# A change to a kernel

A Trainium2 kernel in Tile. Each change is traced through the code before it is run; then its result is given, and at the end why.

## The inputs

From the reference program:

~~~python
D_MODEL = 4096
BATCH = 1
SEQ = 256
DEPTH = 1
GRID_W = 64
CTX_LEN = 256
EXPAND = 2
MIX_W = EXPAND * D_MODEL
LRU_W = MIX_W // 2
POOL_W = MIX_W - LRU_W
LRU_HEADS = 16
LRU_HEAD_DIM = LRU_W // LRU_HEADS
CONV_W = 4
CONV_LEFT = 1
LRU_C = 8.0
POOL_WINDOWS = (2, 4, 8, 16)
POOL_GROUPS = len(POOL_WINDOWS)
POOL_GROUP_DIM = POOL_W // POOL_GROUPS
EPS = 1e-6
kernel_name = 'hybrid_rglru_pool_dit_block'
_drawn_inputs = setup_inputs
def setup_inputs(seed: int = 0) -> dict:
    key = jax.random.key(seed)
    ks = jax.random.split(key, 20)
    D = D_MODEL
    f32 = jnp.float32
    x = jax.random.normal(ks[0], (BATCH, SEQ, D), f32)
    c = jax.random.normal(ks[1], (BATCH, D), f32)
    ctx = jax.random.normal(ks[2], (BATCH, CTX_LEN, D), f32)
    c_ctx = jax.random.normal(ks[3], (D,), f32)
    w_ada = jax.random.normal(ks[4], (DEPTH, D, 3 * D), f32) * (0.5 * D ** -0.5)
    b_ada = 0.01 * jax.random.normal(ks[5], (DEPTH, 3 * D), f32)
    g_norm = 1.0 + 0.05 * jax.random.normal(ks[6], (DEPTH, D), f32)
    w_in = jax.random.normal(ks[7], (DEPTH, D, 2 * MIX_W), f32) * D ** -0.5
    conv_w = jax.random.normal(ks[8], (DEPTH, CONV_W, LRU_W), f32) * CONV_W ** -0.5
    conv_b = 0.01 * jax.random.normal(ks[9], (DEPTH, LRU_W), f32)
    a_target = jax.random.uniform(ks[10], (DEPTH, 2, LRU_W), f32, minval=0.9, maxval=0.999) ** (1.0 / LRU_C)
    lru_lambda = jnp.log(a_target) - jnp.log1p(-a_target)
    w_rgate = jax.random.normal(ks[11], (DEPTH, 2, LRU_HEADS, LRU_HEAD_DIM, LRU_HEAD_DIM), f32) * LRU_HEAD_DIM ** -0.5
    b_rgate = 0.01 * jax.random.normal(ks[12], (DEPTH, 2, LRU_W), f32)
    w_igate = jax.random.normal(ks[13], (DEPTH, 2, LRU_HEADS, LRU_HEAD_DIM, LRU_HEAD_DIM), f32) * LRU_HEAD_DIM ** -0.5
    b_igate = 0.01 * jax.random.normal(ks[14], (DEPTH, 2, LRU_W), f32)
    w_pool = jax.random.normal(ks[15], (DEPTH, POOL_GROUPS, POOL_GROUP_DIM, POOL_GROUP_DIM), f32) * POOL_GROUP_DIM ** -0.5
    b_pool = 0.01 * jax.random.normal(ks[16], (DEPTH, POOL_W), f32)
    pool_scale = 1.0 + 0.1 * jax.random.normal(ks[17], (DEPTH, POOL_W), f32)
    w_out = jax.random.normal(ks[18], (DEPTH, MIX_W, D), f32) * MIX_W ** -0.5
    g_final = 1.0 + 0.05 * jax.random.normal(ks[19], (D,), f32)
    return {'x': x, 'c': c, 'ctx': ctx, 'c_ctx': c_ctx, 'w_ada': w_ada, 'b_ada': b_ada,
            'g_norm': g_norm, 'w_in': w_in, 'conv_w': conv_w, 'conv_b': conv_b,
            'lru_lambda': lru_lambda, 'w_rgate': w_rgate, 'b_rgate': b_rgate,
            'w_igate': w_igate, 'b_igate': b_igate, 'w_pool': w_pool, 'b_pool': b_pool,
            'pool_scale': pool_scale, 'w_out': w_out, 'g_final': g_final}
def setup_inputs(seed=0):
    import zlib
    import numpy as np
    out = dict(_drawn_inputs(seed))
    spreads = {}
    factors = {'b_ada': 2.9,
     'g_norm': 2.701,
     'conv_b': 4.109,
     'b_rgate': 64.0,
     'b_igate': 64.0,
     'b_pool': 8.0,
     'pool_scale': 4.641}
    for name, (base, spread) in spreads.items():
        noise = np.random.default_rng([zlib.crc32(name.encode()), seed]).standard_normal(out[name].shape)
        drawn = base * np.exp(spread * noise) if base else spread * noise
        out[name] = __import__('jax').numpy.asarray(drawn.astype(out[name].dtype))
    for name, factor in factors.items():
        out[name] = (out[name] * factor).astype(out[name].dtype)
    return out
~~~

## The kernel

This version passes the check below.

~~~python
from contextlib import ExitStack
import concourse.bass as bass
import concourse.tile as tile
from concourse import bass_utils, mybir
from concourse._compat import with_exitstack
F32 = mybir.dt.float32
F32R = mybir.dt.float32r
AF = mybir.ActivationFunctionType
ALU = mybir.AluOpType
ADD, SUB, MUL = ALU.add, ALU.subtract, ALU.mult
P = 128
D = 4096
KT = D // P
T = 256
T2 = 2 * T
HEADS = 16
KEEP = 8
DELAY = 8
GATE3 = (0.06, 0.68)
GATE_FROM, GATE_END = 0.9, 0.99
SPILL_Y = 10
EPS = 1e-6
POOL_ADDS = 3
EARLY = 4
NPREP = 3
LAGS = (0, 2, 5, 7, 10)
LRU_SPAN = 90
RAWB, HIB, LOB = 6, 4, 3
LOOK = 4
LOOK_A = 2
X_STEP = 4
SHARES = (16, 4, 12, 4, 0, 0, 0, 0, 0, 0, 0, 0)
CHUNKS = (2, 2, 4, 4, 4, 4, 4, 4, 4)
W = 1024
_VEC = {}
_n = 0
for _name, _cnt in (("b_ada", 96), ("g_norm", 32), ("conv_w", 128), ("conv_b", 32),
                    ("lam", 64), ("b_r", 64), ("b_i", 64), ("b_pool", 32),
                    ("pool_scale", 32), ("g_final", 32)):
    _VEC[_name] = (_n, _cnt)
    _n += _cnt
NVEC = _n
def spread(main, side, lo=0.0, hi=1.0):
    out, done, n = [], 0, len(main)
    a, b = lo * n, hi * n
    for i, m in enumerate(main):
        out.append(m)
        want = min(len(side), max(0, int((i + 1 - a) / (b - a) * len(side) + 1e-9)))
        while done < want:
            out.append(side[done])
            done += 1
    return out + side[done:]
@with_exitstack
def block_kernel(ctx, tc, xc, cvec, vecs, consts, w_ss, w_gate, w_xa, w_lat, w_pool, w_rec, w_out, out):
    nc = tc.nc
    act, dve, pe = nc.scalar, nc.vector, nc.tensor
    cpool = ctx.enter_context(tc.tile_pool(name="consts", bufs=1))
    spool = ctx.enter_context(tc.tile_pool(name="slots", bufs=61))
    tpool = ctx.enter_context(tc.tile_pool(name="temps", bufs=14))
    dram = ctx.enter_context(tc.tile_pool(name="spill", bufs=1, space=bass.MemoryType.DRAM))
    rawp = ctx.enter_context(tc.tile_pool(name="raw", bufs=RAWB))
    hip = ctx.enter_context(tc.tile_pool(name="hi", bufs=HIB))
    lop = ctx.enter_context(tc.tile_pool(name="lo", bufs=LOB))
    ps_mm = ctx.enter_context(tc.tile_pool(name="ps_mm", bufs=4, space=bass.MemoryType.PSUM))
    ps_2 = ctx.enter_context(tc.tile_pool(name="ps_2", bufs=2, space=bass.MemoryType.PSUM))
    def slot(name, dt=F32):
        return spool.tile([P, 512], dt, name=name, tag="s")
    def temp(name, dt=F32):
        return tpool.tile([P, 512], dt, name=name, tag="t")
    def mm_tile():
        return ps_mm.tile([P, 512], F32, name="mm", tag="mm")
    def wide_tile():
        return ps_2.tile([P, 1024], F32, name="wide", tag="wide")
    def load_raw(src):
        t = rawp.tile([P, W], F32, name="raw", tag="raw")
        nc.sync.dma_start(out=t, in_=src)
        return t
    def load_w(src, eng=None):
        raw = load_raw(src)
        hi = hip.tile([P, W], F32R, name="hi", tag="hi")
        act.copy(out=hi, in_=raw)
        lo = lop.tile([P, W], F32R, name="lo", tag="lo")
        (eng or dve).tensor_tensor(out=lo, in0=raw, in1=hi.bitcast(F32), op=SUB)
        return hi, lo
    def run(events):
        queues = {}
        for kind, look in (("w", LOOK), ("a", LOOK_A)):
            queues[kind] = [[e for e in events if e[0] == kind], [], 0, look]
        for e in events:
            if e[0] == "s":
                e[1]()
                continue
            for kind in ("w", "a"):
                q = queues[kind]
                q[2] += e[0] == kind
                while len(q[1]) < min(len(q[0]), q[2] + q[3]):
                    n = q[0][len(q[1])]
                    q[1].append(load_w(n[1], n[3]) if kind == "w" else load_raw(n[1]))
            q = queues[e[0]]
            r, q[1][q[2] - 1] = q[1][q[2] - 1], None
            e[2](r)
    def W_(src, f, eng=None):
        return ("w", src, f, eng)
    def A_(src, f):
        return ("a", src, f)
    def S_(f):
        return ("s", f)
    def split(hi, lo, src):
        act.copy(out=hi, in_=src)
        dve.tensor_tensor(out=lo, in0=src, in1=hi.bitcast(F32), op=SUB)
    cst = cpool.tile([P, 276], F32, name="cst")
    nc.sync.dma_start(out=cst, in_=consts)
    ident = cst[:, 0:4]
    sel = cst[:, 4:20].rearrange("p (v m) -> p v m", v=4)
    inv_cnt = cst[:, 20:276].rearrange("p (g t) -> p g t", g=4)
    sc = temp("sc")[:, 0:2 * KT].rearrange("p (k v) -> p k v", v=2)
    nc.sync.dma_start(out=sc, in_=cvec)
    vec = cpool.tile([P, NVEC], F32, name="vec")
    ones = cpool.tile([P, P], F32, name="ones")
    nc.gpsimd.memset(ones, 1.0)
    def vcol(name, i):
        o = _VEC[name][0] + i
        return vec[:, o:o + 1]
    def vrange(name, a, b):
        o = _VEC[name][0]
        return vec[:, o + a:o + b]
    sig = temp("sig")[:, 0:2 * KT].rearrange("p (k v) -> p k v", v=2)
    act.activation(out=sig, in_=sc, func=AF.Sigmoid)
    sc6 = cpool.tile([P, KT, 6], F32, name="sc6")
    nc.gpsimd.memset(sc6, 0.0)
    dve.tensor_tensor(out=sc6[:, :, 2:4], in0=sc, in1=sig, op=MUL)
    act.activation(out=sig, in_=sig, func=AF.Sqrt)
    def rstd_of(ps, r, v, s):
        dve.tensor_scalar(out=v, in0=ps, scalar1=1.0 / D, scalar2=EPS, op0=MUL, op1=ADD)
        act.activation(out=s, in_=v, func=AF.Sqrt)
        dve.reciprocal(out=r, in_=s)
        dve.tensor_tensor(out=v, in0=v, in1=r, op=MUL)
        dve.tensor_tensor(out=v, in0=v, in1=r, op=MUL)
        dve.scalar_tensor_tensor(out=r, in0=v, scalar=-3.0, in1=r, op0=ADD, op1=MUL)
    colA = cpool.tile([P, KT, 2], F32, name="colA")
    colB = cpool.tile([P, KT, 2], F32, name="colB")
    gate = cpool.tile([P, KT], F32, name="gate")
    b1, gn, gf = vrange("b_ada", 32, 64), vrange("g_norm", 0, 32), vrange("g_final", 0, 32)
    NC = len(CHUNKS)
    chunk_kt, ss_base, xa_base = [], [0], [0]
    k0 = 0
    for n in CHUNKS:
        chunk_kt.append((k0, n))
        k0 += n
        ss_base.append(ss_base[-1] + n * 8)
        xa_base.append(xa_base[-1] + n * 4)
    def take_rows(rows_ps, nv, width):
        rb = temp("rows")
        act.copy(out=rb[0:nv, :width], in_=rows_ps[0:nv, :width])
        return rb
    def to_cols(rb, nv, width, dst):
        cols = mm_tile()
        nb = width // P
        for b in range(nb):
            pe.matmul(out=cols[:, nv * b:nv * b + nv], lhsT=rb[0:nv, b * P:(b + 1) * P], rhs=ident[0:nv, 0:nv],
                      start=True, stop=True)
        dst(cols[:, 0:nv * nb].rearrange("p (b v) -> p b v", v=nv))
    def finish_mod(c, shift, scale):
        k0, n = chunk_kt[c]
        def b3(ap):
            return ap.unsqueeze(2).broadcast_to([P, n, 2])
        A, B = colA[:, k0:k0 + n, :], colB[:, k0:k0 + n, :]
        dve.tensor_tensor(out=B, in0=shift, in1=b3(vrange("b_ada", k0, k0 + n)), op=ADD)
        dve.tensor_tensor(out=A, in0=scale, in1=b3(b1[:, k0:k0 + n]), op=ADD)
        dve.tensor_tensor(out=A, in0=A, in1=b3(gn[:, k0:k0 + n]), op=MUL)
    def accumulate(raw, j, width, k, accs, nv, part, fins, first, last):
        seg = raw[:, j * width:(j + 1) * width]
        for v in range(nv):
            s = sc6[:, k, 2 + v:3 + v]
            if first:
                dve.tensor_scalar(out=accs[v][:, :width], in0=seg, scalar1=s, scalar2=None, op0=MUL)
            elif not last:
                dve.scalar_tensor_tensor(out=accs[v][:, :width], in0=seg, scalar=s, in1=accs[v][:, :width],
                                         op0=MUL, op1=ADD)
            else:
                for h in range(width // part):
                    fin = temp("fin")
                    cut = slice(h * part, (h + 1) * part)
                    dve.scalar_tensor_tensor(out=fin[:, :part], in0=seg[:, cut], scalar=s, in1=accs[v][:, cut],
                                             op0=MUL, op1=ADD)
                    fins[h, v] = fin
    def ada_units(c):
        k0, n = chunk_kt[c]
        part = n * P
        width = 2 * part
        per = W // width
        nt = KT // per
        shared = [i for i in range(nt) if (i + 1) * SHARES[c] // nt > i * SHARES[c] // nt]
        own = [i for i in range(nt) if i not in shared]
        total = len(shared) * per * 2 + (4 if own else 0)
        st = {"n": 0}
        def product(lhsT, rhs):
            if st["n"] == 0:
                st["rows"] = mm_tile()
            pe.matmul(out=st["rows"][0:4, :part], lhsT=lhsT, rhs=rhs, start=(st["n"] == 0), stop=(st["n"] == total - 1))
            st["n"] += 1
        def unit(i):
            def f(raw):
                for j in range(per):
                    k = i * per + j
                    if i in shared:
                        for h in range(2):
                            o = j * width + h * part
                            product(sc6[:, k, 2 - 2 * h:6 - 2 * h], raw[:, o:o + part])
                        continue
                    first = i == own[0] and j == 0
                    if first:
                        st["accs"] = [wide_tile(), wide_tile()]
                        st["fin"] = {}
                    accumulate(raw, j, width, k, st["accs"], 2, part, st["fin"], first, i == own[-1] and j == per - 1)
            return A_(w_ss[ss_base[c] + i], f)
        def rows():
            for m in range(4 if own else 0):
                product(sel[:, m, :], st["fin"][m // 2, m % 2][:, :part])
            st["rb"] = take_rows(st["rows"], 4, part)
        def cols():
            to_cols(st["rb"], 4, part, lambda cols: finish_mod(c, cols[:, :, 0:2], cols[:, :, 2:4]))
        return [unit(i) for i in range(nt)], S_(rows), S_(cols)
    def gate_units(grp):
        st = {}
        def unit(k):
            def f(raw):
                if k == 0:
                    st["accs"] = [wide_tile()]
                    st["fin"] = {}
                accumulate(raw, 0, W, k, st["accs"], 1, 512, st["fin"], k == 0, k == KT - 1)
            return A_(w_gate[grp, k], f)
        def rows():
            r = mm_tile()
            for h in range(2):
                pe.matmul(out=r[0:2, :], lhsT=sel[:, h, 0:2], rhs=st["fin"][h, 0], start=(h == 0), stop=(h == 1))
            st["rb"] = take_rows(r, 2, 512)
        def cols():
            o = grp * 8
            def dst(cols):
                g = gate[:, o:o + 8].rearrange("p (h b) -> p b h", h=2)
                bias = vrange("b_ada", 64 + o, 64 + o + 8).rearrange("p (h b) -> p b h", h=2)
                dve.tensor_tensor(out=g, in0=cols, in1=bias, op=ADD)
            to_cols(st["rb"], 2, 512, dst)
        return [unit(k) for k in range(KT)], S_(rows), S_(cols)
    hT = [None] * KT
    hc = [None] * KT
    def prep_h(k):
        def f():
            x = xt[k]
            if k >= CHUNKS[0]:
                dve.tensor_tensor(out=x, in0=x, in1=rstd, op=MUL)
            for v in range(2):
                xs = x[:, v * T:(v + 1) * T]
                act.activation(out=xs, in_=xs, func=AF.Identity, scale=colA[:, k, v:v + 1], bias=colB[:, k, v:v + 1])
            hi, lo = temp("hhi", F32R), temp("hlo", F32R)
            split(hi, lo, x)
            hc[k] = (hi, lo)
        return S_(f)
    def keep_h(k):
        def f():
            hi, lo = hc[k]
            t = slot("hT", F32R)
            act.copy(out=t[:, 0:T], in_=hi.bitcast(F32)[:, 0:T])
            act.copy(out=t[:, T:T2], in_=lo.bitcast(F32)[:, 0:T])
            hT[k] = t
            hc[k] = None
        return S_(f)
    acc = [None] * 32
    xa_sp = [None] * (2 * KEEP) + [dram.tile([P, 512], F32, name=f"xa_sp{o}") for o in range(2 * KEEP, 32)]
    ya_sp = [dram.tile([P, 512], F32, name=f"ya_sp{h}") for h in range(HEADS)]
    def xa_units(c):
        k0, n = chunk_kt[c]
        per = W // n // P
        def unit(i):
            def f(w):
                hi, lo = (t.rearrange("p (k m) -> p k m", k=n) for t in w)
                for j in range(per):
                    o = i * per + j
                    ps = mm_tile()
                    for k in range(n):
                        a, b = hc[k0 + k]
                        wh, wl = hi[:, k, j * P:(j + 1) * P], lo[:, k, j * P:(j + 1) * P]
                        pe.matmul(out=ps, lhsT=wh, rhs=a, start=(k == 0), stop=False)
                        pe.matmul(out=ps, lhsT=wh, rhs=b, start=False, stop=False)
                        pe.matmul(out=ps, lhsT=wl, rhs=a, start=False, stop=(k == n - 1))
                    if c == 0:
                        acc[o] = slot("acc")
                        act.copy(out=acc[o], in_=ps)
                    elif c < NC - 1 and o % 4 < POOL_ADDS:
                        part = temp("part")
                        act.copy(out=part, in_=ps)
                        nc.gpsimd.tensor_tensor(out=acc[o], in0=acc[o], in1=part, op=ADD)
                    else:
                        dve.tensor_tensor(out=acc[o], in0=ps, in1=acc[o], op=ADD)
                    if c == NC - 1 and o >= 2 * KEEP:
                        nc.sync.dma_start(out=xa_sp[o], in_=acc[o])
                        acc[o] = None
            return W_(w_xa[xa_base[c] + i], f, nc.gpsimd)
        return [unit(i) for i in range(32 // per)]
    s_neg = cpool.tile([P, 64], F32, name="s_neg")
    s_half = cpool.tile([P, 64], F32, name="s_half")
    def softplus():
        lam = vrange("lam", 0, 64)
        wk = temp("spw")
        neg, ab, sp, sn, q, q2, p = (wk[:, i * 64:(i + 1) * 64] for i in range(7))
        dve.tensor_scalar(out=neg, in0=lam, scalar1=-1.0, scalar2=None, op0=MUL)
        dve.tensor_tensor(out=ab, in0=lam, in1=neg, op=ALU.max)
        act.activation(out=sp, in_=ab, func=AF.Sigmoid)
        act.activation(out=sn, in_=ab, func=AF.Sigmoid, scale=-1.0)
        dve.scalar_tensor_tensor(out=q, in0=sp, scalar=2.0, in1=sn, op0=MUL, op1=ADD)
        dve.reciprocal(out=q, in_=q)
        dve.tensor_tensor(out=q, in0=q, in1=sn, op=MUL)
        dve.tensor_tensor(out=q2, in0=q, in1=q, op=MUL)
        dve.tensor_scalar(out=p, in0=q2, scalar1=2.0 / 19, scalar2=2.0 / 17, op0=MUL, op1=ADD)
        for m in (15, 13, 11, 9, 7, 5, 3, 1):
            dve.tensor_tensor(out=p, in0=p, in1=q2, op=MUL)
            dve.tensor_scalar(out=p, in0=p, scalar1=2.0 / m, scalar2=None, op0=ADD)
        dve.tensor_tensor(out=p, in0=p, in1=q, op=MUL)
        dve.tensor_scalar(out=neg, in0=neg, scalar1=0.0, scalar2=None, op0=ALU.max)
        dve.tensor_tensor(out=p, in0=p, in1=neg, op=ADD)
        dve.tensor_scalar(out=s_neg, in0=p, scalar1=-8.0, scalar2=None, op0=MUL)
        dve.tensor_scalar(out=s_half, in0=p, scalar1=4.0, scalar2=None, op0=MUL)
    ada = [ada_units(c) for c in range(NC)] + [([],)]
    xt = []
    first = ada[0][0] + list(ada[0][1:])
    def first_unit():
        e = first.pop(0)
        if e[0] == "s":
            e[1]()
        else:
            e[2](load_raw(e[1]))
    for k in range(KT):
        t = slot("x")
        nc.sync.dma_start(out=t, in_=xc[k])
        xt.append(t)
        if k == 0:
            ssq = temp("ssq")
            act.activation(out=ssq, in_=t, func=AF.Square)
        else:
            sq = temp("sq")
            act.activation(out=sq, in_=t, func=AF.Square)
            dve.tensor_tensor(out=ssq, in0=ssq, in1=sq, op=ADD)
        if k == 1:
            nc.sync.dma_start(out=vec, in_=vecs)
            dve.tensor_scalar(out=b1, in0=b1, scalar1=1.0, scalar2=None, op0=ADD)
            dve.tensor_scalar(out=gn, in0=gn, scalar1=-0.5, scalar2=None, op0=MUL)
            dve.tensor_scalar(out=gf, in0=gf, scalar1=-0.5, scalar2=None, op0=MUL)
        if k % X_STEP == X_STEP - 1 and len(first) > 2:
            first_unit()
    stat = mm_tile()
    pe.matmul(out=stat, lhsT=ones, rhs=ssq, start=True, stop=True)
    rstd = slot("rstd")
    rstd_of(stat, rstd, temp("v"), temp("s"))
    for k in range(CHUNKS[0]):
        dve.tensor_tensor(out=xt[k], in0=xt[k], in1=rstd, op=MUL)
    while first:
        first_unit()
    events = [prep_h(k) for k in range(CHUNKS[0])]
    early = 0
    for c in range(NC):
        main = xa_units(c)
        if c + 1 < NC:
            k1, n1 = chunk_kt[c + 1]
            preps = [prep_h(k) for k in range(k1, k1 + n1)]
            au, ar, ac = ada[c + 1]
            au = au[early:]
            nxt = ada[c + 2][0]
            cut = len(nxt) // EARLY
            lag = [nxt[cut * LAGS[i] // 10:cut * LAGS[i + 1] // 10] for i in range(4)]
            keeps = [keep_h(k) for k in range(chunk_kt[c][0], k1)]
            events += spread(main, au + lag[0] + [ar] + lag[1] + [ac] + lag[2] + preps[:NPREP] + lag[3]) + keeps + preps[NPREP:]
            early = cut
        else:
            events += main + [keep_h(k) for k in range(chunk_kt[c][0], KT)]
        if c == 1:
            events.append(S_(softplus))
    def lru_pieces(h):
        st = {}
        def conv(j):
            def f():
                if j == 0:
                    st["u"], st["hi"], st["lo"], st["ya"] = [], [], [], slot("ya")
                ct = 2 * h + j
                x = acc[ct]
                if x is None:
                    x = slot("xa")
                    nc.sync.dma_start(out=x, in_=xa_sp[ct])
                u = temp("u")
                act.activation(out=u, in_=x, func=AF.Identity, scale=vcol("conv_w", 32 + ct), bias=vcol("conv_b", ct))
                x3 = x.rearrange("p (s t) -> p s t", s=2)
                u3 = u.rearrange("p (s t) -> p s t", s=2)
                for tap, dst, src in ((0, slice(1, T), slice(0, T - 1)),
                                      (2, slice(0, T - 1), slice(1, T)),
                                      (3, slice(0, T - 2), slice(2, T))):
                    dve.scalar_tensor_tensor(out=u3[:, :, dst], in0=x3[:, :, src], scalar=vcol("conv_w", tap * 32 + ct),
                                             in1=u3[:, :, dst], op0=MUL, op1=ADD)
                hi, lo = temp("uhi", F32R), temp("ulo", F32R)
                split(hi, lo, u)
                st["u"].append(u)
                st["hi"].append(hi)
                st["lo"].append(lo)
            return S_(f)
        def gates(d):
            def f(w):
                wh, wl = (t.rearrange("p (g k m) -> p g k m", g=2, k=2) for t in w)
                st["ps"] = []
                for jo in range(2):
                    ps = wide_tile()
                    m = slice(jo * P, (jo + 1) * P)
                    for g in range(2):
                        o = ps[:, g * 512:(g + 1) * 512]
                        for k in range(2):
                            pe.matmul(out=o, lhsT=wh[:, g, k, m], rhs=st["hi"][k], start=(k == 0), stop=False)
                            pe.matmul(out=o, lhsT=wh[:, g, k, m], rhs=st["lo"][k], start=False, stop=False)
                            pe.matmul(out=o, lhsT=wl[:, g, k, m], rhs=st["hi"][k], start=False, stop=(k == 1))
                    st["ps"].append(ps)
            return W_(w_rec[h, d], f)
        def sigm(d, jo):
            def f():
                if jo == 0:
                    st["r"], st["i"], st["t"] = [], [], []
                ps = st["ps"][jo]
                col = d * 32 + 2 * h + jo
                r, i = temp("r"), temp("i")
                act.activation(out=r, in_=ps[:, 0:512], func=AF.Sigmoid, bias=vcol("b_r", col))
                act.activation(out=i, in_=ps[:, 512:1024], func=AF.Sigmoid, bias=vcol("b_i", col))
                dve.tensor_tensor(out=i, in0=i, in1=st["u"][jo], op=MUL)
                st["r"].append(r)
                st["i"].append(i)
            return S_(f)
        def expo(d):
            def f():
                for jo in range(2):
                    col = d * 32 + 2 * h + jo
                    t, r = temp("t"), st["r"][jo]
                    st["t"].append(t)
                    act.activation(out=t, in_=r, func=AF.Tanh, scale=s_half[:, col:col + 1])
                for jo in range(2):
                    col = d * 32 + 2 * h + jo
                    r = st["r"][jo]
                    act.activation(out=r, in_=r, func=AF.Exp, scale=s_neg[:, col:col + 1])
            return S_(f)
        def root(d):
            def f():
                for t in st["t"]:
                    act.activation(out=t, in_=t, func=AF.Sqrt)
            return S_(f)
        def scan(d, jo):
            def f():
                a, b, y = st["r"][jo], st["i"][jo], st["t"][jo]
                dst = st["ya"][:, jo * T:(jo + 1) * T]
                dve.scalar_tensor_tensor(out=y, in0=a, scalar=1.0, in1=y, op0=ADD, op1=MUL)
                dve.tensor_tensor(out=b, in0=b, in1=y, op=MUL)
                if d == 0:
                    dve.tensor_tensor_scan(out=y[:, T:T2], data0=a[:, T:T2], data1=b[:, T:T2], initial=0.0,
                                           op0=MUL, op1=ADD)
                    dve.tensor_tensor_scan(out=dst, data0=a[:, 0:T], data1=b[:, 0:T],
                                           initial=y[:, T2 - 1:T2], op0=MUL, op1=ADD)
                else:
                    dve.tensor_tensor_scan(out=y[:, ::-1], data0=a[:, ::-1], data1=b[:, ::-1], initial=0.0,
                                           op0=MUL, op1=ADD)
                    dve.tensor_tensor(out=dst, in0=dst, in1=y[:, 0:T], op=ADD)
                    if jo == 1:
                        nc.sync.dma_start(out=ya_sp[h], in_=st["ya"])
            return S_(f)
        def post(d):
            return [sigm(d, 0), sigm(d, 1), expo(d), root(d), scan(d, 0), scan(d, 1)]
        return [conv(0), conv(1)], [gates(0)] + post(0) + [gates(1)], post(1)
    def fold(ps, dst):
        tmp = temp("fold")
        act.copy(out=tmp[:, 0:T], in_=ps[:, T:T2])
        a, b = ps[:, 0:T], tmp[:, 0:T]
        if len(dst.shape) == 3:
            a = a.rearrange("p (r t) -> p r t", r=4)
            b = b.rearrange("p (r t) -> p r t", r=4)
        dve.tensor_tensor(out=dst, in0=a, in1=b, op=ADD)
    def block_units(srcs, rhs, evac):
        st = {}
        ng = len(srcs)
        def unit(i):
            def f(w):
                if i == 0:
                    st["ps"] = [mm_tile(), mm_tile()]
                hi, lo = (t.rearrange("p (k m) -> p k m", k=4) for t in w)
                for j in range(2):
                    ps = st["ps"][j]
                    for k in range(4):
                        a = rhs[4 * i + k]
                        first = i == 0 and k == 0
                        last = i == ng - 1 and k == 3
                        m = slice(j * P, (j + 1) * P)
                        pe.matmul(out=ps, lhsT=hi[:, k, m], rhs=a, start=first, stop=False)
                        pe.matmul(out=ps[:, 0:T], lhsT=lo[:, k, m], rhs=a[:, 0:T], start=False, stop=last)
                    if i == ng - 1:
                        evac(j, ps)
            return W_(srcs[i], f)
        return [unit(i) for i in range(ng)]
    yb = [None] * 16
    ya = [None] * 16
    pads = []
    def make_pads():
        for i in range(2):
            p = slot("pad")[:, 0:320].rearrange("p (r t) -> p r t", r=4)
            nc.gpsimd.memset(p, 0.0)
            pads.append(p)
    def pool_units(g):
        units = []
        z = [None] * 8
        win = 2 << g
        def evac_x(ct):
            def f(j, ps):
                pad = pads[j]
                mid = pad[:, :, 8:72]
                fold(ps, mid)
                cur, n, step = pad, 80, 1
                while step < win:
                    nxt = slot("pl")[:, 0:320].rearrange("p (r t) -> p r t", r=4)
                    n -= step
                    dve.tensor_tensor(out=nxt[:, :, 0:n], in0=cur[:, :, 0:n], in1=cur[:, :, step:step + n], op=ADD)
                    cur = nxt
                    step *= 2
                zf = slot("zf")[:, 0:T].rearrange("p (r t) -> p r t", r=4)
                o = 8 - win // 2
                cnt = inv_cnt[:, g:g + 1, :].broadcast_to([P, 4, 64])
                dve.tensor_tensor(out=zf, in0=cur[:, :, o:o + 64], in1=cnt, op=MUL)
                dve.tensor_tensor(out=zf, in0=zf, in1=mid, op=SUB)
                zz = slot("z", F32R)
                split(zz[:, 0:T], zz[:, T:T2], zf.rearrange("p r t -> p (r t)"))
                z[ct + j] = zz
            return f
        def evac_y(blk):
            def f(j, ps):
                ct = g * 8 + blk * 2 + j
                if j == 0:
                    yb[ct // 2] = slot("yb")
                dst = yb[ct // 2][:, j * T:(j + 1) * T]
                fold(ps, dst)
                dve.tensor_scalar(out=dst, in0=dst, scalar1=vcol("b_pool", ct), scalar2=vcol("pool_scale", ct),
                                  op0=ADD, op1=MUL)
            return f
        for blk in range(4):
            units += block_units([w_lat[g * 4 + blk, i] for i in range(8)], hT, evac_x(2 * blk))
        prods = []
        for blk in range(4):
            prods += block_units([w_pool[g, blk, i] for i in range(2)], z, evac_y(blk))
        return units, prods
    def gated_units(base, ymix, spilled):
        units = []
        def evac(blk):
            def f(j, ps):
                if j == 0 and spilled is not None:
                    ymix[blk] = slot("ya2") if blk < 12 else temp("ya3")
                    nc.sync.dma_start(out=ymix[blk], in_=spilled[blk])
                v, s = temp("gv"), temp("gs")
                fold(ps, v[:, 0:T])
                act.activation(out=s[:, 0:T], in_=v[:, 0:T], func=AF.Sigmoid)
                dst = ymix[blk][:, j * T:(j + 1) * T]
                dve.tensor_tensor(out=v[:, 0:T], in0=v[:, 0:T], in1=s[:, 0:T], op=MUL)
                dve.tensor_tensor(out=dst, in0=dst, in1=v[:, 0:T], op=MUL)
            return f
        for blk in range(16):
            units += block_units([w_lat[base + blk, i] for i in range(8)], hT, evac(blk))
        return units
    main, late = [], []
    for g in range(4):
        units, prods = pool_units(g)
        main += units[:DELAY] + late + units[DELAY:]
        late = prods
    units = gated_units(16, yb, None)
    main += units[:DELAY] + late + units[DELAY:] + gated_units(32, ya, ya_sp)
    rec = []
    prev = []
    for h in range(HEADS):
        conv, mid, post = lru_pieces(h)
        rec += conv + prev + mid
        prev = post
    rec += prev
    events.append(S_(make_pads))
    events += rec[:2]
    both = spread(main, rec[2:], 0.0, LRU_SPAN / 100)
    gu, gr, gc = gate_units(0)
    both = spread(both, gu, GATE_FROM, GATE_END)
    events += both[:-4] + [gr] + both[-4:-1] + [gc] + both[-1:]
    mix = [None] * 64
    def make_mix(n):
        def f():
            src = (yb + ya)[n]
            for j in range(2):
                t = slot("mix", F32R) if n < 30 else temp("mix2", F32R)
                split(t[:, 0:T], t[:, T:T2], src[:, j * T:(j + 1) * T])
                mix[2 * n + j] = t
        return S_(f)
    sums = {}
    ys = []
    y_sp = [dram.tile([P, 512], F32, name=f"y_sp{b}") for b in range(SPILL_Y)]
    def out_evac(blk):
        def f(j, ps):
            ct = 2 * blk + j
            if j == 0:
                xr = temp("xr")
                nc.sync.dma_start(out=xr.rearrange("p (k t) -> p k t", k=2),
                                  in_=xc[ct:ct + 2, :, 0:T].rearrange("k p t -> p k t"))
                ys.append(xr)
            y = ys[blk][:, j * T:(j + 1) * T]
            v = temp("ov")[:, 0:T]
            fold(ps, v)
            dve.scalar_tensor_tensor(out=y, in0=v, scalar=gate[:, ct:ct + 1], in1=y, op0=MUL, op1=ADD)
            if ct == 0:
                sums["s"] = temp("ssum")[:, 0:T]
                act.activation(out=sums["s"], in_=y, func=AF.Square)
            else:
                act.activation(out=v, in_=y, func=AF.Square)
                if ct < 30:
                    dve.tensor_tensor(out=sums["s"], in0=sums["s"], in1=v, op=ADD)
                else:
                    sums[ct] = v
            act.activation(out=y, in_=y, func=AF.Identity, scale=gf[:, ct:ct + 1])
            if j == 1 and blk < SPILL_Y:
                nc.sync.dma_start(out=y_sp[blk], in_=ys[blk])
        return f
    def warm_sqrt():
        t = temp("warm")[:, 0:1]
        act.activation(out=t, in_=ones[:, 0:1], func=AF.Sqrt)
    events += [make_mix(n) for n in range(4)] + [S_(warm_sqrt)]
    main = [block_units([w_out[blk, i] for i in range(16)], mix, out_evac(blk)) for blk in range(16)]
    pair = [u for two in zip(main[0], main[1]) for u in two]
    main = spread(pair, [make_mix(n) for n in range(4, 32)], 0.0, 28 / 32) + [u for m in main[2:] for u in m]
    side, held = [], []
    for grp in range(1, 4):
        gu, gr, gc = gate_units(grp)
        side += gu[:2] + held[:1] + gu[2:4] + held[1:] + gu[4:]
        held = [gr, gc]
    side += held
    events += spread(main, side, GATE3[0], GATE3[1])
    run(events)
    for blk in range(SPILL_Y):
        ys[blk] = slot("y")
        nc.sync.dma_start(out=ys[blk], in_=y_sp[blk])
    stat = mm_tile()
    for i, part in enumerate((sums["s"], sums[30], sums[31])):
        pe.matmul(out=stat[:, 0:T], lhsT=ones, rhs=part, start=(i == 0), stop=(i == 2))
    rf = temp("rf")[:, 0:T]
    rstd_of(stat[:, 0:T], rf, temp("v")[:, 0:T], temp("s")[:, 0:T])
    for blk in range(16):
        y = ys[blk].rearrange("p (k t) -> p k t", k=2)
        dve.tensor_tensor(out=y, in0=y, in1=rf.unsqueeze(1).broadcast_to([P, 2, T]), op=MUL)
        nc.sync.dma_start(out=out[2 * blk:2 * blk + 2].rearrange("k p t -> p k t"), in_=y)
def _cols(v):
    import numpy as np
    return np.ascontiguousarray(np.asarray(v).reshape(-1, P).T)
def _tiles(w, kt, cols):
    import numpy as np
    k, n = w.shape
    return w.reshape(k // (kt * P), kt, P, n // cols, cols).transpose(3, 0, 2, 1, 4)
def layout(i):
    import numpy as np
    a = {k: np.asarray(v) for k, v in i.items()}
    x, ctx = a["x"][0], a["ctx"][0]
    xc = np.concatenate([x.T.reshape(KT, P, T), ctx.T.reshape(KT, P, T)], axis=2)
    cvec = np.stack([_cols(a["c"][0]), _cols(a["c_ctx"])], axis=2)
    vecs = np.concatenate([_cols(a["b_ada"][0]), _cols(a["g_norm"][0]), _cols(a["conv_w"][0]), _cols(a["conv_b"][0]),
                           _cols(a["lru_lambda"][0]), _cols(a["b_rgate"][0]), _cols(a["b_igate"][0]),
                           _cols(a["b_pool"][0]), _cols(a["pool_scale"][0]), _cols(a["g_final"])], axis=1)
    consts = np.zeros((P, 276), np.float32)
    for v in range(4):
        consts[v, v] = 1.0
        consts[:, 4 + 5 * v] = 1.0
    t = np.arange(64)
    for g in range(4):
        w = 2 << g
        lo = np.maximum(t - w // 2, 0)
        hi = np.minimum(t + w - 1 - w // 2, 63) + 1
        consts[:, 20 + g * 64:20 + (g + 1) * 64] = (np.float32(1.0) / (hi - lo).astype(np.float32))[None, :]
    w_ada, w_in, w_o = a["w_ada"][0], a["w_in"][0], a["w_out"][0]
    ss, xa = [], []
    k0 = 0
    for n in CHUNKS:
        c0, c1 = k0 * P, (k0 + n) * P
        wd = n * P
        s = np.stack([w_ada[:, c0:c1], w_ada[:, D + c0:D + c1]], axis=1)
        per = W // (2 * wd)
        ss.append(s.reshape(KT // per, per, P, 2 * wd).transpose(0, 2, 1, 3).reshape(-1, P, W))
        xa.append(_tiles(w_in[c0:c1, 0:D], n, W // n).reshape(-1, P, W))
        k0 += n
    w_ss = np.concatenate(ss)
    w_xa = np.concatenate(xa)
    w_gate = np.ascontiguousarray(w_ada[:, 2 * D:].reshape(KT, P, 4, W).transpose(2, 0, 1, 3))
    lat = np.empty((48, 8, P, W), np.float32)
    for n, (c0, c1) in enumerate(((D, 2 * D), (3 * D, 4 * D), (2 * D, 3 * D))):
        lat[n * 16:(n + 1) * 16] = _tiles(w_in[:, c0:c1], 4, 256).reshape(16, 8, P, W)
    pool = np.stack([_tiles(a["w_pool"][0, g], 4, 256).reshape(4, 2, P, W) for g in range(4)])
    rec = np.stack([a["w_rgate"][0], a["w_igate"][0]], axis=2)
    rec = np.ascontiguousarray(rec.reshape(2, 16, 2, 2, P, 256).transpose(1, 0, 4, 2, 3, 5)).reshape(16, 2, P, W)
    wo = np.concatenate([w_o[D:], w_o[:D]], axis=0)
    wo = np.ascontiguousarray(_tiles(wo, 4, 256)).reshape(16, 16, P, W)
    r = dict(xc=xc, cvec=cvec, vecs=vecs, consts=consts, w_ss=w_ss, w_gate=w_gate, w_xa=w_xa, w_lat=lat,
             w_pool=pool, w_rec=rec, w_out=wo)
    return {k: np.ascontiguousarray(v) for k, v in r.items()}
def kernel(**inputs):
    import numpy as np
    import concourse.bacc as bacc
    from concourse.bass_utils import run_bass_kernel_spmd
    nc = bacc.Bacc("TRN2", target_bir_lowering=False, num_devices=1)
    arrays, args = {}, []
    for name, a in layout(inputs).items():
        arrays["in_" + name] = a
        args.append(nc.dram_tensor("in_" + name, a.shape, mybir.dt.from_np(a.dtype), kind="ExternalInput").ap())
    out = nc.dram_tensor("out_0", (KT, P, T), F32, kind="ExternalOutput").ap()
    with tile.TileContext(nc) as tc:
        block_kernel(tc, *args, out)
    r = run_bass_kernel_spmd(nc, [arrays], core_ids=[0])
    y = np.asarray(r.results[0]["out_0"])
    return np.ascontiguousarray(y.reshape(D, T).T).reshape(1, T, D)
~~~

## The check

Each version is built for the chip and then run in the instruction-level simulator with its race detector on. The run must end, and the outputs must be finite and agree with the reference within bounds. A version can fail by a data race, a semaphore race, a deadlock, NaN or inf, wrong values, a read of memory that it has not written, or a refusal by the build. The simulator fills memory that was never written with NaN and refuses most reads of bytes that still belong to an earlier tile. Tile gives a tile its slot at its first write; tiles of one tag take their slots in the order in which the code first writes them, while other ready work may be reordered; a deadlock over slots is found when the kernel is built. The race detector takes semaphore waits and drains, with what follows from them, as order. Queue order serves between TensorE's matmuls and transposes, except in the row-tile case below; on another engine it does not order a compute instruction's write after an earlier compute instruction's read, whatever the distance. It also counts as data races, when nothing orders them, two engines on one PSUM bank and 32-partition quadrant, reads included; two matmuls from different row tiles of one tiling mode into one bank and quadrant; and two Pool instructions in which different Q7 cores both read or both write the same 16 partitions, the cores being counted from each operand's start partition. A wait on an engine's compute instruction covers its earlier compute instructions. Most reads of SBUF or PSUM bytes last written under another tensor's name are refused, padding included.

## Change 1, to the kernel above

~~~diff
--- before.py
+++ after.py
@@ -14,7 +14,7 @@
 T = 256
 T2 = 2 * T
 HEADS = 16
-KEEP = 8
+KEEP = 10
 DELAY = 8
 GATE3 = (0.06, 0.68)
 GATE_FROM, GATE_END = 0.9, 0.99
~~~

### Trace

1. The diff has one hunk: `KEEP` goes from 8 to 10, so `2 * KEEP` goes from 16 to 20. It touches `xa_sp` (DRAM pool `spill`), the test `o >= 2 * KEEP` in `xa_units`, the test `if x is None` in `conv`, and the lifetime of `acc[16..19]` in tag "s" (`bufs=61`). No PSUM tile or shape changes.

2. Indices. `xa_sp` has 20 `None` entries and 12 DRAM tiles, o = 20..31. In chunk 8, `dma_start(out=xa_sp[o], in_=acc[o])` and `acc[o] = None` run for o = 20..31 only. `conv` uses `ct = 2 * h + j`. For h = 0 and h = 9 (ct 18, 19), `acc[ct]` is the resident tile, last written by `dve.tensor_tensor(out=acc[o], in0=ps, in1=acc[o])`. For h = 10..15 it is `None` and `xa_sp[20..31]` is reloaded, each written under its own name by the spill DMA. No `None` reaches a DMA, and the values read are unchanged.

3. The remaining question is whether 61 slots of tag "s" suffice. A tile holds its slot from first write to last access.

4. First phase. It starts with 32 `x` and `rstd`, 33 tiles. Chunk 0 (n = 2, per = 4, 8 units) adds 32 `acc`. `prep_h` for 0 and 1 has released two `x`, and the preps for 2 and 3 come late in the side list, so the peak is near 61 to 63 less those releases. After that each `keep_h` adds one `hT` per released `x`. `KEEP` first acts in chunk 8, so this part is untouched.

5. End of chunk 8. All `x` and `rstd` are released, and `hT[0..27]` are live. The keeps add four: 32 `hT` + 20 `acc` = 52 (48 before). Two pads make 54. `rec[:2]` adds `ya` for h = 0 and releases `acc[0]` and `acc[1]`: 53.

6. Schedule of `both`. Each pool group has 32 units and 8 products, and the gated parts have 128 each, so `main` has 160 + 256 = 416 entries. Each head has 2 + 8 + 6 = 16 pieces, so `rec[2:]` has 254, spread over 0.9 × 416 = 374.4 entries, or 0.678 per entry. In `rec`, head 0 fills 0..9. Head h ≥ 1 starts its conv at 10 + 16(h−1), which is side index 8 + 16(h−1). Conv(0) of head h follows main count (9 + 16(h−1))/0.678: h1 14, h2 37, h3 61, h4 85, h5 108, h6 132, h7 155, h8 179, h9 202. Each head releases two `acc`. `ya` of head h−1 lives until `prev` ends six pieces after that conv, so one or two `ya` are live.

7. Main positions, counted from 1: g0 units 1–32; g1 33–40; g0 products 41–48; g1 49–72; g2 73–80; g1 products 81–88; g2 89–112; g3 113–120; g2 products 121–128; g3 129–152; gated 153–160; g3 products 161–168. Each block of 8 units adds two `z`. A group's 8 `z` are read up to its last product unit, and the products add 4 `yb`.

8. Count = 32 `hT` + 2 pads + `acc` + `ya` + `z` + `yb` + transient.
 - Entry 8: `acc` 18, `ya` 1, `z` 2, total 55.
 - Entry 32: `acc` 16 (h0 and h1 done), `ya` 1 (head 0's post ends at side 16, entry 24), `z` 8: 34 + 16 + 1 + 8 = 59, with up to two transients near the end. In the j = 1 evac there are 7 `z`, then `pl`, `zf` and `zz`. `pl` is released after the MUL, so `zf` + `zz` gives 34 + 16 + 1 + 7 + 2 = 60. That fits.
 - Entry 37–39: `ya` for h2 makes 60, then `acc[4]` and `acc[5]` are released, leaving 58. `ya` of h1 lives until side 32, entry 48.
 - Entry 40, `evac_x` of g1 (win 4, two `pl`): j = 0 peaks at 60 and leaves 59; j = 1 peaks at 61 and leaves 60. That is `acc` 14, `ya` 2, `z` 10.

9. Products of g0. Entry 42 runs `evac_y(0)`, and `yb[0] = slot("yb")` makes 61. Entry 44 asks for `yb[1]`, the 62nd. Is anything released earlier? All eight g0 `z` are read again by blocks 2 and 3, at entries 45–48. `ya` of h1 is released by `scan(1, 1)` at side index 31, after entry 48 (32/0.678 = 47.2). Could reordering pull that scan forward? It allocates no "s" tile, but `sigm` and `expo` for h1 (side 26–28, entries 40–43) precede entry 44 in tag "t", so it can finish. That frees one slot for `yb[1]`.

10. Entry 46 asks for `yb[2]`, with `ya` down to 1: 34 + 14 + 1 + 10 + 3 = 62. Block 3's matmuls need only two `mm` tiles and weights, so with 4 `mm` bufs they might run and release `z`. Block 2 holds two `mm`, and block 3 can take the other two. All g0 `z` are then released by entries 47–48, provided the weight tiles arrive. `lo` is written on DVE, though `LOOK = 4` traces those loads before entry 46. Tags "hi", "lo" and "raw" free as the matmuls run, and none depends on `yb[2]`. For entry 44, block 1 holds two banks and block 2 the other two, so progress there rests on step 9's `ya`, whose `gates(1)` for h1 ran earlier. The slack is exactly one slot at each point.

11. Later peak. Entry 80: `acc` 12, `ya` 1, `z` 10, `yb` 4 gives 61 after the evac. During j = 1, 60 are live and the `pl` chain needs two at once (`nxt` written while `cur` is read), making 62. The `z` of g1 are released only by products 81–88. Block 0 can run on the two free `mm` banks, but its evac needs `yb[4]`, written after these `pl` in tag order. `acc[8]` is released by conv h4, whose `ya` slot is also later. `ya` of h3 needs post(1), whose `temp` writes come after conv h4's `u`; `u` itself can be written, as it reads `acc[8]`. Conv(0) needs no `ya` write, since `ya` is first written in `scan`, so both `acc` could be released early, if tag "t" order allows. It does not: the `fold` temps of entries 82 and 84 precede `u` at entry 85, entry 84's fold needs `mm` banks for block 1, and block 0's banks wait on `yb[4]`. One bank, j = 0 of entry 80, is free and j = 1's frees after its fold, so block 1 can run and the escape stays open.

12. Weighing. In program order the demand exceeds 61 at entries 44–48 and 80, and by more at 82–88 (`yb` 5..8: 62 to 65 less releases). At 82, `yb[4]` makes 62, and 84 and 86 need two more. Conv h4 frees only two `acc`, and `z` frees only after block 3, which needs banks held by blocks awaiting `yb`. The escapes rely on reordering with no slack, so a slot deadlock found at build is the likely first failure.

Verdict before the run: it deadlocks (chance of passing: 17 in 100).

### Result

The version deadlocked.

~~~text
DeadlockException: Deadlock detected!
Tile yb_10703 (needed by I-10706, InstTensorTensor from kernel.py::477) is waiting for a slot of tag 's' of pool 'slots' (bufs=61); all of that tag's slots are held by acc_660, acc_669, acc_678, acc_687, acc_726, acc_735, acc_744, acc_753, hT_1490, hT_1493, hT_2297, hT_2300, hT_2303, hT_2306, hT_3080, hT_3083, hT_3086, hT_3089, hT_3863, hT_3866, hT_3869, hT_3872, hT_4646, hT_4649, hT_4652, hT_4655, hT_5429, hT_5432, hT_5435, hT_5438, hT_6178, hT_6181, hT_6184, hT_6187, hT_6753, hT_6756, hT_6759, hT_6762, hT_960, hT_963, pad_6765, pad_6767, yb_10643, yb_8080, yb_8146, yb_8203, yb_8262, yb_9332, [cut]
Tile mm_10789 (needed by I-10791, InstMatmult from kernel.py::493) is waiting for a slot of tag 'mm' (without tag= or offset=, a tile's tag is its name) of pool 'ps_mm' (bufs=4); all of that tag's slots are held by mm_10666, mm_10667, mm_10732, mm_10733.
Tile fold_10765 (needed by I-10766, InstTensorCopy from kernel.py::472) is waiting for a slot of tag 't' of pool 'temps' (bufs=14); all of that tag's slots are held by fold_10704, fold_10716, i_10625, i_10685, r_10624, r_10684, t_10720, t_10722, u_10193, u_10246, uhi_10198, uhi_10251, ulo_10199, ulo_10252.
Tile lo_10754 (needed by I-10755, InstTensorTensor from kernel.py::83) is waiting for a slot of tag 'lo' (without tag= or offset=, a tile's tag is its name) of pool 'lo' (bufs=3); all of that tag's slots are held by lo_10664, lo_10693, lo_10730.
Tile raw_10870 (needed by I-10871, InstDMACopy from kernel.py::76) is waiting for a slot of tag 'raw' (without tag= or offset=, a tile's tag is its name) of pool 'raw' (bufs=6); all of that tag's slots are held by raw_10750, raw_10783, raw_10811, raw_10842, raw_6018, raw_6058.
Tile hi_10785 (needed by I-10786, InstTensorCopy from kernel.py::81) is waiting for a slot of tag 'hi' (without tag= or offset=, a tile's tag is its name) of pool 'hi' (bufs=4); all of that tag's slots are held by hi_10662, hi_10691, hi_10728, hi_10752.
[cut]
~~~

## Trying a fix

The message has `yb_10703` waiting for one of 61 "s" slots. Eight `acc` are listed, so heads 0 to 5 are past `conv`; its `yb` names fit the second product block of group 2, entry 124 of `main`, likely, as the holder list is cut. Recounted there: 32 `hT`, 2 pads, 8 `acc`, 10 `z` and 10 `yb` make 62. `KEEP = 10` adds four of those `acc`. The same count gives 62 at entry 46, 63 at entries 84 and 86, 63 at entry 126 and 62 inside the last group-3 evacuation. At a block's last unit, four `z` are already free. A repair must supply two slots if it keeps `KEEP = 10` and this order of entries, but SBUF is almost full: the pools take 206848 bytes per partition besides `consts`. One `raw` buffer of 4096 bytes equals two slots, and five remain enough.

~~~diff
--- before.py
+++ after.py
@@ -26,5 +26,5 @@
 LAGS = (0, 2, 5, 7, 10)
 LRU_SPAN = 90
-RAWB, HIB, LOB = 6, 4, 3
+RAWB, HIB, LOB = 5, 4, 3
 LOOK = 4
 LOOK_A = 2
@@ -56,5 +56,5 @@
     act, dve, pe = nc.scalar, nc.vector, nc.tensor
     cpool = ctx.enter_context(tc.tile_pool(name="consts", bufs=1))
-    spool = ctx.enter_context(tc.tile_pool(name="slots", bufs=61))
+    spool = ctx.enter_context(tc.tile_pool(name="slots", bufs=63))
     tpool = ctx.enter_context(tc.tile_pool(name="temps", bufs=14))
     dram = ctx.enter_context(tc.tile_pool(name="spill", bufs=1, space=bass.MemoryType.DRAM))
~~~

With 63 slots every recounted demand fits in program order, so no `yb` has to wait for later work. Total SBUF is unchanged. The new risk is `raw`: before any event at most four raws are needed, two or three for the "a" queue and two or one for "w" loads beyond the three `lo` buffers, so five suffice. Values do not change. The remaining doubt is a miscount, since the peaks use all 63 slots. Chance of passing: 88 in 100.

The patched version passed the check.

The run confirms that 63 slots and five `raw` buffers build and pass; it was not run on a chip. The patch cures the fault, giving up one load buffer; a `hi` buffer might serve instead, untested. "A repair must supply two slots" holds for program order with `KEEP = 10` kept; one was not tried. "At a block's last unit, four `z` are already free" holds only for a group's block 3.

## Why change 1 failed

The rule comes from the message and the code's lifetimes: a tag must hold every tile between its first write and last use, unless reordering can release one first. Here it could not. Blocks 1 and 2 held all `mm` banks that block 3 needed; block 2's fold lacked a temp, and head 5 held twelve of 14. Before the change, four more spilled `acc` kept entry 124 at 58.

On a chip. The build stops while the instructions are being ordered, so no program exists and nothing reaches a chip.

The trace in hindsight. Right mechanism, wrong place: step 12 blamed entries 44–48, 80 and 82–88 and never counted 121–128, where the stall is. Its cycle (`yb` waits, banks held, block 3 frees `z`) decided the forecast. `ya` was counted from conv, though first written in `scan`:
- Step 5, "53": 52.
- Step 6, "one or two `ya`": at most one.
- Step 8, "total 55", "= 59", "`ya` 2": 54, 58, one `ya` (59 at entry 40). Its "= 60" is 59, conv of head 2 takes no `ya`, "leaving 58" is 57, and the peaks at entry 40 are 59 and 60.
- Step 9, "makes 61", "the 62nd": 60, the 61st.
- Step 10, "`ya` down to 1": 0 after that release, total 61. Entry 44 does not rest on that release, since `yb[1]` fits; entry 46 is the first to ask for a 62nd.
- Step 11, "61 after the evac", "60 are live", "making 62": 60, 59, 61; no `ya` is live during entry 80.
- Step 12, "exceeds 61 at entries 44–48 and 80": entries 44 and 80 reach exactly 61; of these entries only 46–47 exceed it in program order.

A wait at `yb[9]` shows that both earlier peaks were survived by reordering. Step 4's peak was an estimate.

To carry over. When a change keeps tiles of a fixed-`bufs` tag alive longer, count live tiles from first write to last access at every peak until the extra tiles are released. At each count above `bufs`, check whether the releasing instructions need slots of other tags that the waiting work holds.
